# A change to a kernel

A Trainium2 kernel in Tile. Each change is traced through the code before it is run; then its result is given, and at the end why.

## The inputs

From the reference program:

~~~python
D_MODEL = 1024
BATCH = 1
SEQ = 2048
DEPTH = 1
HEAD_DIM = 64
N_HEADS_A = 8
N_KV_A = 2
GROUP_A = N_HEADS_A // N_KV_A
WINDOW_A = 128
N_HEADS_B = 8
DILATED_PATTERNS = ((128, 1), (512, 4), (2048, 16))
WIDTH_A = N_HEADS_A * HEAD_DIM
WIDTH_B = N_HEADS_B * HEAD_DIM
D_MIX = WIDTH_A + WIDTH_B
KV_WIDTH_A = N_KV_A * HEAD_DIM
D_IN_PROJ = WIDTH_A + 2 * KV_WIDTH_A + 3 * WIDTH_B
N_BIAS_HEADS = N_HEADS_A + N_HEADS_B
NUM_BUCKETS = 32
MAX_DISTANCE = 1024
D_FF = 4 * D_MODEL
PLE_DIM = 256
EPS = 1e-6
NEG = -1e30
kernel_name = "hybrid_wingqa_dilated_sandwich_layer"
_drawn_inputs = setup_inputs
def setup_inputs(seed: int = 0) -> dict:
    key = jax.random.key(seed)
    ks = jax.random.split(key, 20)
    nrm = lambda k, shape, scale: (jax.random.normal(k, shape, jnp.float32) * scale)
    gain = lambda k, n: 1.0 + nrm(k, (DEPTH, n), 0.02)
    return {
        "x": nrm(ks[0], (BATCH, SEQ, D_MODEL), 1.0),
        "p": nrm(ks[1], (DEPTH, BATCH, SEQ, PLE_DIM), 1.0),
        "rel_bias_table": nrm(ks[2], (NUM_BUCKETS, N_BIAS_HEADS), 0.5),
        "g_pre_mix": gain(ks[3], D_MODEL),
        "w_in": nrm(ks[4], (DEPTH, D_MODEL, D_IN_PROJ), D_MODEL ** -0.5),
        "sink_a": nrm(ks[5], (DEPTH, N_HEADS_A), 0.5),
        "g_out_a": gain(ks[6], WIDTH_A),
        "g_out_b": gain(ks[7], WIDTH_B),
        "w_o": nrm(ks[8], (DEPTH, D_MIX, D_MODEL), D_MIX ** -0.5),
        "g_post_mix": gain(ks[9], D_MODEL),
        "g_pre_mlp": gain(ks[10], D_MODEL),
        "w_up": nrm(ks[11], (DEPTH, D_MODEL, D_FF), D_MODEL ** -0.5),
        "w_down": nrm(ks[12], (DEPTH, D_FF, D_MODEL), D_FF ** -0.5),
        "g_post_mlp": gain(ks[13], D_MODEL),
        "w_ple_proj": nrm(ks[14], (DEPTH, PLE_DIM, D_MODEL), PLE_DIM ** -0.5),
        "w_ple_gate": nrm(ks[15], (DEPTH, D_MODEL, D_MODEL), D_MODEL ** -0.5),
        "b_ple_gate": nrm(ks[16], (DEPTH, D_MODEL), 0.02),
        "g_post_ple": gain(ks[17], D_MODEL),
    }
def setup_inputs(seed=0):
    import zlib
    import numpy as np
    out = dict(_drawn_inputs(seed))
    spreads = {}
    factors = {'sink_a': 8.0,
     'g_out_a': 21.637,
     'g_out_b': 22.469,
     'g_post_mix': 11.269,
     'g_pre_mlp': 15.962,
     'g_post_mlp': 18.641,
     'b_ple_gate': 29.97,
     'g_post_ple': 25.605}
    for name, (base, spread) in spreads.items():
        noise = np.random.default_rng([zlib.crc32(name.encode()), seed]).standard_normal(out[name].shape)
        drawn = base * np.exp(spread * noise) if base else spread * noise
        out[name] = __import__('jax').numpy.asarray(drawn.astype(out[name].dtype))
    for name, factor in factors.items():
        out[name] = (out[name] * factor).astype(out[name].dtype)
    return out
~~~

## The kernel

This version passes the check below. Parts that the changes do not touch are left out, as marked.

~~~python
import itertools
import math
from contextlib import ExitStack
import numpy as np
import concourse.bacc as _bacc
import concourse.bass as bass
import concourse.tile as tile
from concourse import mybir
from concourse.bass_utils import run_bass_kernel_spmd
F32 = mybir.dt.float32
F32R = mybir.dt.float32r
AF = mybir.ActivationFunctionType
ALU = mybir.AluOpType
PSUM = bass.MemoryType.PSUM
DRAM = bass.MemoryType.DRAM
D = 1024
S = 2048
# ... lines 18 to 30 left out
def _bucket(rel):
    half, max_exact = 16, 8
# ... lines 33 to 44 left out
    for i, (dil, half) in enumerate(((1, 128), (1, 64), (4, 64), (16, 64))):
# ... lines 46 to 49 left out
def layer(ctx, tc, a, out):
    nc = tc.nc
    pe, act, dve, pool, sp = nc.tensor, nc.scalar, nc.vector, nc.gpsimd, nc.sync
# ... lines 53 to 63 left out
    dram = ctx.enter_context(tc.tile_pool(name="dram", bufs=1, space=DRAM))
    cst = ctx.enter_context(tc.tile_pool(name="cst", bufs=1, reuse_waits="tile"))
# ... lines 66 to 74 left out
    hd = dram.tile([S, D], F32, name="hd")
# ... lines 76 to 81 left out
    ident = cst.tile([128, 128], F32, name="ident")
# ... lines 83 to 98 left out
        r = sml.tile([128, 1], F32, name="rstd", tag="rstd")
# ... lines 100 to 103 left out
        act.activation(junk, src, AF.Square, scale=1.0 / 32.0, accum_out=ms)
# ... lines 105 to 109 left out
        act.activation(hi, src, AF.Copy, scale=g)
        dve.scalar_tensor_tensor(lo, src, g, hi.bitcast(F32), op0=ALU.mult, op1=ALU.subtract)
    def mm3(ps, n, lh, ll, rh, rl):
        for k in range(n):
            pe.matmul(ps, lh(k), rh(k), start=k == 0, stop=False)
            pe.matmul(ps, lh(k), rl(k), start=False, stop=False)
            pe.matmul(ps, ll(k), rh(k), start=False, stop=k == n - 1)
# ... lines 117 to 139 left out
    def mm3_pieces(ps, n, lh, ll, rh, rl, per=2):
        for k in range(n):
            pe.matmul(ps, lh(k), rh(k), start=k == 0, stop=False)
            pe.matmul(ps, lh(k), rl(k), start=False, stop=False)
            pe.matmul(ps, ll(k), rh(k), start=False, stop=k == n - 1)
            if k % per == per - 1:
                yield
    def run(gen):
        for _ in gen:
            pass
    stage = ExitStack()
    keep_ = ExitStack()
    ox = keep_.enter_context(tc.tile_pool(name="ox", bufs=4, side="right", reuse_waits="tile"))
    sg = keep_.enter_context(tc.tile_pool(name="sg", bufs=2, side="right", reuse_waits="tile"))
    raws = keep_.enter_context(tc.tile_pool(name="raws", bufs=2, side="right", reuse_waits="tile"))
    wcp = stage.enter_context(tc.tile_pool(name="wcp", bufs=2, side="right", reuse_waits="tile"))
    u23 = ExitStack()
    up23 = u23.enter_context(tc.tile_pool(name="up23", bufs=1, side="right", reuse_waits="tile"))
# ... lines 158 to 160 left out
    for tb in range(4):
        p_ = up01 if tb < 2 else up23
        u.append((p_.tile([128, 8, 512], F32R, name=f"uhi{tb}"), p_.tile([128, 8, 512], F32R, name=f"ulo{tb}")))
# ... lines 164 to 176 left out
        ps = psm.tile([128, 512], F32, name="psm", tag="psm")
        yield from mm3_pieces(ps, 8, lambda k: w[:, 0, k], lambda k: w[:, 1, k], lambda k: uh[:, k], lambda k: ul[:, k])
        t = sg.tile([128, 512], F32, name="sgt", tag="sgt")
# ... lines 180 to 184 left out
            t = sg.tile([128, 512], F32, name="sgt", tag="sgt")
# ... lines 186 to 200 left out
    with ExitStack() as st:
        pst = st.enter_context(tc.tile_pool(name="pst", bufs=3, space=PSUM, reuse_waits="tile"))
        psm = st.enter_context(tc.tile_pool(name="psm", bufs=5, space=PSUM, reuse_waits="tile"))
        with ExitStack() as st1:
            w1 = st1.enter_context(tc.tile_pool(name="w1", bufs=2, side="right", reuse_waits="tile"))
            xp = st1.enter_context(tc.tile_pool(name="xp", bufs=3, side="right", reuse_waits="tile"))
# ... lines 207 to 214 left out
                    r = sml.tile([128, 1], F32, name="rstd", tag="rstd")
# ... lines 216 to 229 left out
            for tb in range(4):
                for n in range(4):
                    if tb == 0 and n < 3:
                        c, pl = ((VA0, w1), (0, wcp), (128, wcp))[n]
# ... lines 234 to 238 left out
        with ExitStack() as st1:
            tp = st1.enter_context(tc.tile_pool(name="tp", bufs=1, side="right", reuse_waits="tile"))
# ... lines 241 to 257 left out
        with ExitStack() as st1:
            wvp = st1.enter_context(tc.tile_pool(name="wvp", bufs=1, side="right", reuse_waits="tile"))
# ... lines 260 to 268 left out
                ps = psm.tile([128, 512], F32, name="psm", tag="psm")
                mm3(ps, 8, lambda k: uh[:, k, ts_], lambda k: ul[:, k, ts_], lambda k: wv[:, 0, k], lambda k: wv[:, 1, k])
                t = sg.tile([128, 512], F32, name="sgt", tag="sgt")
# ... lines 272 to 274 left out
        qp = att_a.enter_context(tc.tile_pool(name="qp", bufs=2, side="right", reuse_waits="tile"))
        kp = att_a.enter_context(tc.tile_pool(name="kp", bufs=1, side="right", reuse_waits="tile"))
# ... lines 277 to 299 left out
    psm = att_ps.enter_context(tc.tile_pool(name="psm", bufs=2, space=PSUM, reuse_waits="tile"))
# ... lines 301 to 304 left out
    ordered.enter_context(tc.manual_schedule(engines=set(ORDERED)))
# ... lines 306 to 343 left out
        for hh in range(2):
# ... lines 345 to 352 left out
    clock, todo = [0], {}
    def later(dt, fn):
        todo.setdefault(clock[0] + dt, []).append(fn)
    def tick():
        while clock[0] in todo:
# ... lines 358 to 378 left out
    with ExitStack() as st:
        ap2 = st.enter_context(tc.tile_pool(name="ap2", bufs=1, reuse_waits="tile"))
        ep = st.enter_context(tc.tile_pool(name="ep", bufs=4, reuse_waits="tile"))
        pp = st.enter_context(tc.tile_pool(name="pp", bufs=4, reuse_waits="tile"))
        bp = st.enter_context(tc.tile_pool(name="bp", bufs=2, reuse_waits="tile"))
# ... lines 384 to 394 left out
        for hh in range(2):
# ... lines 396 to 410 left out
        def a_item(pair, n):
# ... lines 412 to 424 left out
                ps = box["ps"] = [ps_s.tile([128, 512], F32, name="ps_s", tag="ps_s") for _ in range(2)]
# ... lines 426 to 444 left out
            def turn():
                box["et"] = []
                for hh in range(2):
                    pt = ps_t.tile([128, 4, 128], F32, name="pt", tag="pt")
                    for kb in range(nb):
                        pe.transpose(pt[:, kb, :], box["e"][:, hh, off + 128 * kb : off + 128 * kb + 128], ident)
                    et = pp.tile([128, 3, 128], F32, name="et", tag="et")
                    if hh:
                        act.activation(et[:, 0:nb], pt[:, 0:nb], AF.Copy)
                    else:
                        dve.tensor_copy(et[:, 0:nb], pt[:, 0:nb])
                    box["et"].append(et)
# ... lines 457 to 490 left out
        for _ in range(5):
# ... lines 492 to 512 left out
    def load_o(pl, opl, otag, pst, tag, src, t):
        o = opl.tile([128, 4, 128], F32, name="o", tag=otag)
        sp.dma_start(o, src[:, 128 * t : 128 * t + 128].rearrange("(c p) s -> p c s", p=128))
        def halves():
# ... lines 517 to 520 left out
            pool.tensor_tensor(o[:, 0:2], o[:, 0:2], o[:, 2:4], op=ALU.add)
            pool.tensor_tensor(o[:, 0], o[:, 0], o[:, 1], op=ALU.add)
            return oh_, ol_
        def norm():
# ... lines 525 to 527 left out
            dve.tensor_scalar(ms, ps, 1.0 / 512.0, EPS, op0=ALU.mult, op1=ALU.add)
# ... lines 529 to 532 left out
    def load_wo_k(pl, tag, bufs, kk):
        raw = raws.tile([128, 1024], F32, name="wraw", tag="wraw")
        sp.dma_start(raw, w_o[:, kk, :])
        def halves():
            w = pl.tile([128, 2, 8, 128], F32R, name="wo", tag=tag, bufs=bufs).rearrange("p t k n -> p t (k n)")
# ... lines 538 to 540 left out
    def load_wo(grp, to):
        def part(k):
            if k < 4:
                halves = load_wo_k(*((wcp, "wc", 2) if k < 2 else (wop, f"wo{k}", 1)), 4 * grp + k)
                later(2, lambda: (to.append(halves()), part(k + 1)))
        part(0)
    def load_wo_first(to):
        def part(k):
            halves = load_wo_k(*((wcp, "wc", 2) if k < 2 else (wop, f"wo{k}", 1)), k)
            later(4, lambda: to.append(halves()))
        for k, dt in enumerate((0, 0, 4, 5)):
            later(dt, lambda k=k: part(k))
    A1 = [0, 8, 112, 120] + [8 * c - 4 for c in range(1, 16)]
    wopx = ExitStack()
    wop = wopx.enter_context(tc.tile_pool(name="wop", bufs=2, side="right", reuse_waits="tile"))
    oms = [ox.tile([128, 512], F32, name="om", tag="rl") for _ in range(4)]
    with ExitStack() as st:
        bm = st.enter_context(tc.tile_pool(name="bm", bufs=1, reuse_waits="tile"))
        ep = st.enter_context(tc.tile_pool(name="ep", bufs=3, reuse_waits="tile"))
        pp = st.enter_context(tc.tile_pool(name="pp", bufs=2, reuse_waits="tile"))
        bp = st.enter_context(tc.tile_pool(name="bp", bufs=1, reuse_waits="tile"))
        xp = st.enter_context(tc.tile_pool(name="xp", bufs=1, side="right", reuse_waits="tile"))
# ... lines 563 to 566 left out
        def load_bias(pair, i, texts=None):
# ... lines 568 to 577 left out
            def part(hh):
                text, b = texts[hh] if texts else load_text(i, 2 * pair + hh), bs[hh]
                later(0 if texts else 2, lambda: copies(text, b))
            for hh in range(2):
                bs.append(bp.tile([128, 3, 256], F32, name=f"b{i}", tag=f"b{i}{hh}"))
                later(hh, lambda hh=hh: part(hh))
# ... lines 584 to 590 left out
        def load_sel():
            def part(hf):
                raw = raws.tile([32, S // 2], F32, name="sraw", tag="wraw")
                sp.dma_start(raw, a["sel"][:, hf * S // 2 : (hf + 1) * S // 2])
                later(4, lambda: act.activation(sel[:, hf * S // 2 : (hf + 1) * S // 2], raw, AF.Copy))
            part(0)
            part(1)
        def b_item(pair, p, bank, half):
# ... lines 599 to 601 left out
            first_ = bank == 0 and half == 0
            last_ = bank == 3 and half == 1
            def place(j):
                q, qn, kk, v = box["q"], box["qn"], box["k"], box["vt"]
# ... lines 606 to 620 left out
                rs = slice(128 * r, 128 * r + 128)
                return q[:, rs], kk[:, rs], None, [v[:, r]]
            def scores():
                if first_ and p == 2:
                    if pair == 0:
                        st_b["v"][0, 0] = load_v(0, 0)
                        st_b["b"][0, 0] = load_bias(0, 1, st_b["text"])
                        later(2, lambda: load_wo_first(st_b["wa"]))
                        later(10, lambda: st_b["b"].update({(0, 1): load_bias(0, 2)}))
                        later(12, lambda: st_b["v"].update({(0, 1): load_v(0, 1)}))
                        later(18, load_sel)
# ... lines 632 to 634 left out
                    for hf in range(2):
                        natural(st_b["qn"], st_b["q"][:, hf * S // 2 : (hf + 1) * S // 2], hf, pool.tensor_copy)
                if first_ and p == 0 and pair < 3:
                    st_b["k"][pair + 1] = load_k(pair + 1)
                box.update(q=st_b["q"], qn=st_b["qn"], k=st_b["k"][pair], vt=st_b["v"][pair, p], tm=st_b["tm"], dn=st_b["dn"])
                ps = box["ps"] = [ps_s.tile([128, 512], F32, name="ps_s", tag="ps_s") for _ in range(2)]
                box["at"] = [place(2 * half + jj) for jj in range(2)]
                for jj, (lq, rk, var, vc) in enumerate(box["at"]):
# ... lines 643 to 646 left out
            def probs():
                e = box["e"] = ep.tile([128, 2, 512], F32, name="e", tag="e")
                bs = st_b["b"][pair, p]
                for hh in range(2):
                    for jj, (lq, rk, var, vc) in enumerate(box["at"]):
                        j = 2 * half + jj
# ... lines 653 to 655 left out
                        dve.tensor_tensor_reduce(ej, box["ps"][hh][:, 256 * jj : 256 * jj + w],
                                                 bs[hh] if p == 2 else bs[hh][:, var], scale=1.0, scalar=3.0e38,
                                                 op0=ALU.add, op1=ALU.min, accum_out=tm)
                        act.activation(ej, ej, AF.Exp, bias=tm, scale=-1.0, accum_out=box["dn"][p][:, i : i + 1])
                if last_ and pair < 3:
                    st_b["b"][pair + 1, p] = load_b3(pair + 1) if p == 2 else load_bias(pair + 1, p + 1)
            def turn():
                box["et"] = []
                for hh in range(2):
                    pt = ps_t.tile([128, 512], F32, name="pt", tag="pt")
                    for jj in range(2):
                        for c in range(nch):
                            s0 = 128 * (nch * jj + c)
                            pe.transpose(pt[:, s0 : s0 + 128],
                                         box["e"][:, hh, 256 * jj + 128 * c : 256 * jj + 128 * c + 128], ident)
                    et = pp.tile([128, 512], F32, name="et", tag="et")
                    dve.tensor_copy(et[:, 0 : 2 * w], pt[:, 0 : 2 * w])
                    box["et"].append(et)
                if last_ and p == 1:
                    mixers.append(mix(pair, box["tm"], box["dn"]))
            def values():
                if half == 0:
                    st_b["po"] = ps_o.tile([128, 512], F32, name="po", tag="po")
                po = st_b["po"]
                for jj, (lq, rk, var, vc) in enumerate(box["at"]):
                    j = 2 * half + jj
# ... lines 682 to 686 left out
                if half == 1:
                    opt = ops_[:, op_of(pair, p)]
                    if p == 0:
                        ov = views(opt, 0)[:, :, 32 * bank : 32 * bank + 32].rearrange("p r (j a) -> p r j a", j=4)
                        act.activation(ov, po.rearrange("p (j a r) -> p r j a", j=4, r=R), AF.Copy)
                    elif p == 1:
                        ov = views(opt, 1)[:, :, bank, :].rearrange("p b (m a) -> p b m a", m=4)
                        act.activation(ov, po.rearrange("p (m a b) -> p b m a", m=4, b=4), AF.Copy)
                    else:
                        act.activation(opt[:, 512 * bank : 512 * bank + 512], po, AF.Copy)
                if last_ and pair < 3:
                    st_b["v"][pair + 1, p] = load_v(pair + 1, p)
            return scores, probs, turn, values
        def mix(pair, tms, dns):
# ... lines 701 to 704 left out
            for kind, srcs in enumerate((tms, dns)):
                px = ps_t.tile([32, 3, 128], F32, name="px", tag="pt")
                for p in range(3):
                    pe.transpose(px[:, p, :], srcs[p], ident)
                tr = xp.tile([32, 2, 128], F32, name="tr", tag=f"tr{kind}")
                act.activation(tr[:, 0, :].rearrange("n (r a) -> n r a", r=R),
                               px[:, 0, :].rearrange("n (a r) -> n r a", r=R), AF.Copy)
                act.activation(tr[:, 1, :].rearrange("n (b a) -> n b a", b=4),
                               px[:, 1, :].rearrange("n (a b) -> n b a", b=4), AF.Copy)
                act.activation(sv[:, kind, s2, :], px[:, 2, :], AF.Copy)
# ... lines 715 to 720 left out
            yield
            yield
# ... lines 723 to 728 left out
            yield
            wd = sv[:, 1, :, :]
            dve.tensor_mul(wd, wt, wd)
            z = xp.tile([32, 128], F32, name="z", tag="mn")
            dve.tensor_add(z, wd[:, 0, :], wd[:, 1, :])
            dve.tensor_add(z, z, wd[:, 2, :])
            rz = xp.tile([32, 128], F32, name="rz", tag="rz")
            dve.reciprocal(rz, z)
# ... lines 737 to 745 stand in the diff
                    ps = ps_s.tile([128, 512], F32, name="cps", tag="ps_s")
                    for c, st_, sp_ in ((ch, True, False), (cl, False, True)):
                        pe.matmul(ps[:, 0:384], sel[:, 128 * r : 128 * r + 128], c.rearrange("n k a -> n (k a)"),
                                  start=st_, stop=sp_)
                    ov = ops_[:, lo_ : lo_ + 3, 128 * r : 128 * r + 128]
                    dve.tensor_tensor(ov, ov, ps[:, 0:384].rearrange("p (k n) -> p k n", k=3), op=ALU.mult)
                hs = slice(256 * rr, 256 * rr + 256)
                om = oms[rr // 2][:, 256 * (rr % 2) : 256 * (rr % 2) + 256]
                pool.tensor_tensor(om, ops_[:, lo_, hs], ops_[:, lo_ + 1, hs], op=ALU.add)
                pool.tensor_tensor(om, om, ops_[:, lo_ + 2, hs], op=ALU.add)
# ... lines 756 to 762 stand in the diff
            halves, norm = load_o(wop, raws, "wraw", ps_t, "pt", oad, 0)
            yield
            yield
            oh_, ol_ = halves()
            yield
            for t in range(16):
                ro = norm()
                for hf in range(2):
                    cs = slice(512 * hf, 512 * hf + 512)
                    ps = psm.tile([128, 512], F32, name="psm", tag="psm")
                    for n, _ in enumerate(mm3_pieces(ps, 4, lambda k: oh_[:, k, :], lambda k: ol_[:, k, :],
                                                     lambda k: wa[k][0][:, cs], lambda k: wa[k][1][:, cs])):
                        if t < 15:
                            if hf == 0 and n == 0:
                                halves, norm = load_o(wop, raws, "wraw", ps_t, "pt", oad, t + 1)
                            if hf == 1 and n == 0:
                                nxt = halves()
                        if n == 0:
                            yield
                    mx = sg.tile([128, 512], F32, name="sgt", tag="sgt")
                    act.activation(mx, ps, AF.Copy, scale=ro)
                    act.dma_start(mad[128 * t : 128 * t + 128, cs], mx)
                    yield
                if t < 15:
                    oh_, ol_ = nxt
        def ple():
            pw = [pl.tile([128, S], F32R, name="pw", tag=tag).rearrange("p (k n) -> p k n", k=2)
                  for pl, tag in ((bpre, "bk"), (bpre, "bq"))]
            raw = bpre.tile([128, 2, D], F32, name="wraw", tag="v2")
            sp.dma_start(raw, w_pr)
            for _ in range(4):
                yield
            for k in range(2):
                act.activation(pw[0][:, k], raw[:, k], AF.Copy)
                yield
                dve.tensor_sub(pw[1][:, k], raw[:, k], pw[0][:, k].bitcast(F32))
            p_ts = []
            for pl, tag, t0 in ((bm, "v0", 0), (bpre, "v2", 8)):
                p_t = pl.tile([128, 8, PLE], F32, name="p_t", tag=tag)
                sp.dma_start(p_t, p_v[t0 : t0 + 8].rearrange("r a d -> a r d"))
                p_ts += [p_t[:, r, :] for r in range(8)]
            for _ in range(3):
                yield
# ... lines 806 to 811 left out
            yield
            for t in range(16):
                ph_, pl_ = cur
                for hf in range(2):
                    cs = slice(512 * hf, 512 * hf + 512)
                    ps = psm.tile([128, 512], F32, name="psm", tag="psm")
                    mm3(ps, 2, lambda k: ph_[:, k, :], lambda k: pl_[:, k, :], lambda k: pw[0][:, k, cs],
# ... lines 819 to 827 stand in the diff
        st_b["wa"], st_b["wb"] = [], []
        fill1, fill2 = wo_first(), ple()
        def advance():
            for m in list(mixers):
                if next(m, 0) == 0:
# ... lines 833 to 845 left out
        c_box = [{} for _ in c_order]
# ... lines 847 to 850 left out
        def c_split(n):
# ... lines 852 to 856 left out
            pool.tensor_tensor(o[:, 0:2], o[:, 0:2], o[:, 2:4], op=ALU.add)
            c_box[n]["o"] = oh_, ol_
        def c_norm(n):
# ... lines 860 to 863 left out
            dve.tensor_scalar(ms, ps, 1.0 / 512.0, EPS, op0=ALU.mult, op1=ALU.add)
            ro = c_box[n]["ro"] = sml.tile([128, 1], F32, name="ro", tag="ro")
            pool.tensor_tensor(ro, ms, nhalf, op=ALU.pow)
        def schedule_c(lead):
            for n in range(16):
                later(lead + 2 * n - 4, lambda n=n: c_load(n))
                later(lead + 2 * n - 2, lambda n=n: c_split(n))
        pipe = Pipe(feed_b, ((0, 0), (1, 0), (3, 3), (2, 2)))
        pipe.push([b_item(pair, p, bank, half) for pair in range(4) for p in (2, 0, 1) for bank in range(4)
                   for half in range(2)])
        pipe.drain()
# ... lines 875 to 886 stand in the diff
    attb.close()
    att_ps.close()
    mlp = ExitStack()
    vtp = mlp.enter_context(tc.tile_pool(name="vtp", bufs=1, reuse_waits="tile"))
    mlp1 = ExitStack()
    acp = mlp1.enter_context(tc.tile_pool(name="acp", bufs=1, reuse_waits="tile"))
    mlp2 = ExitStack()
    fus = [mlp2.enter_context(tc.tile_pool(name=f"fu{i}", bufs=1, reuse_waits="tile")) for i in range(2)]
    ru = mlp2.enter_context(tc.tile_pool(name="ru", bufs=1, reuse_waits="tile"))
    psu = mlp2.enter_context(tc.tile_pool(name="psu", bufs=2, space=PSUM, reuse_waits="tile"))
    psd = mlp2.enter_context(tc.tile_pool(name="psd", bufs=1, space=PSUM, reuse_waits="tile"))
    psy = mlp2.enter_context(tc.tile_pool(name="psy", bufs=2, space=PSUM, reuse_waits="tile"))
    mlp2.enter_context(tc.manual_schedule(engines=set(ORDERED)))
    def new_vt(i):
        return [vtp.tile([128, 8, 512], F32R, name=f"vt{i}{j}", tag=f"vt{i}{j}") for j in range(2)]
    vt = [new_vt(0), new_vt(1)]
    def acc_tile(t):
        return acp.tile([128, D], F32, name=f"acc{t}", tag=f"acc{t}")
    cx = ExitStack()
# ... lines 906 to 908 left out
    gb = [acp.tile([128, D], F32, name="gb", tag="gb")]
    sp.dma_start(gb[0], bcast(a["g_post_mix"], D))
    gm = cg.tile([128, D], F32, name="gm")
    junk = cg.tile([128, D], F32, name="junk")
    sp.dma_start(gm, bcast(a["g_pre_mlp"], D))
    def rstd_pool(ms):
        r = sml.tile([128, 1], F32, name="rstd", tag="rstd")
        pool.tensor_scalar(r, ms, EPS, 1.0, op0=ALU.add, op1=ALU.mult)
        pool.tensor_tensor(r, r, nhalf, op=ALU.pow)
        return r
    def c_tile(n, t, box):
# ... lines 920 to 925 stand in the diff
        def fetch_x():
            box["xt"] = cp.tile([128, D], F32, name="xt", tag="xt")
            sp.dma_start(box["xt"], x_v[t])
        def half(hf):
            oh_, ol_ = box["o"]
            ps = box["ps", hf] = psd.tile([128, 512], F32, name="psd", tag=f"psd{(2 * n + hf) % 3}")
            mm3(ps, 4, lambda k: oh_[:, k, :], lambda k: ol_[:, k, :], lambda k: wb[k][0][:, cs[hf]],
                lambda k: wb[k][1][:, cs[hf]])
        def scaled(hf):
            m = box["mx"][:, cs[hf]]
            dve.scalar_tensor_tensor(m, box["ps", hf], box["ro"], m, op0=ALU.mult, op1=ALU.add)
        def rms_(key):
            ms = sml.tile([128, 1], F32, name="ms", tag="ms")
            act.activation(junk, box["mx"], AF.Square, scale=1.0 / 32.0, accum_out=ms)
            box[key] = rstd_pool(ms)
        def norm1():
            dve.scalar_tensor_tensor(box["mx"], box["mx"], box["r1"], gb[0], op0=ALU.mult, op1=ALU.mult)
        def add():
            dve.tensor_add(box["mx"], box["mx"], box["xt"])
        def keep():
# ... lines 946 to 952 stand in the diff
            ps = psy.tile([128, 4, 128], F32, name="pst", tag="psy")
            for k in range(4):
                pe.transpose(ps[:, k, :], box["vn"][:, 512 * h + 128 * k : 512 * h + 128 * k + 128], ident)
            if tb < 2:
                vh, vl = vt[tb]
                act.activation(vh[:, ks, ts_], ps, AF.Copy)
                later(1, lambda: dve.tensor_sub(vl[:, ks, ts_], ps, vh[:, ks, ts_].bitcast(F32)))
                return
            vs = sg.tile([128, 4, 128], F32, name="vs", tag="sgt")
# ... lines 962 to 968 stand in the diff
    for n, t in enumerate(c_order):
        steps, half = c_tile(n, t, c_box[n])
        halves_.append(half)
        for dt, fns in steps.items():
            for fn in fns:
                later(max(0, 2 * n + dt), fn)
    def pair_of(pl, tag, src, to):
        hl = [pl.tile([128, 512], F32R, name=tag + n, tag=tag + n) for n in "hl"]
        act.activation(hl[0], src, AF.Copy)
        later(1, lambda: dve.tensor_sub(hl[1], src, hl[0].bitcast(F32)))
        to.append(hl)
# ... lines 980 to 984 left out
    def up_weights(ahead=3):
        g = ups["next"]
        ups.update(next=g + 1, live=ups["live"] + 1, busy=1)
        raw = ru.tile([128, 8, 128], F32, name="upraw", tag="upraw")
        sp.dma_start(raw, w_up[:, :, 128 * (g % 32) : 128 * (g % 32) + 128])
        hl = upw[g] = []
        def hi(q):
            if q == 0:
                hl.extend(fus[g % 3].tile([128, 8, 128], F32R, name="up" + n, tag="up" + n) for n in "hl")
            act.activation(hl[0][:, 4 * q : 4 * q + 4], raw[:, 4 * q : 4 * q + 4], AF.Copy)
        def lo(q):
            dve.tensor_sub(hl[1][:, 4 * q : 4 * q + 4], raw[:, 4 * q : 4 * q + 4], hl[0][:, 4 * q : 4 * q + 4].bitcast(F32))
            ups["busy"] = 1 - q
        for q in range(2):
            later(ahead + 2 * q, lambda q=q: hi(q))
            later(ahead + 1 + 2 * q, lambda q=q: lo(q))
# ... lines 1001 to 1003 left out
    def reload(i, half):
        vt[i] = new_vt(i)
        def load(q):
            for j in range(2):
                sp.dma_start(vt[i][j][:, 2 * q : 2 * q + 2].bitcast(F32), spl[half][i][:, j, 2 * q : 2 * q + 2])
        for q in range(4):
            later(1 + q, lambda q=q: load(q))
    def split_job(half, i, k, at):
        box = {}
        def fetch():
            box["raw"] = vr.tile([128, 512], F32, name="vraw", tag="vraw")
            sp.dma_start(box["raw"], w_g[:, k, 512 * i : 512 * i + 512] if half else vsp[i, :, k])
        def high():
            box["hl"] = vr.tile([128, 2, 512], F32R, name="vhl", tag="vraw")
            act.activation(box["hl"][:, 0], box["raw"], AF.Copy)
        def low():
            dve.tensor_sub(box["hl"][:, 1], box["raw"], box["hl"][:, 0].bitcast(F32))
        def store():
# ... lines 1022 to 1028 stand in the diff
            sp.dma_start(box["y"], yd[128 * t : 128 * t + 128, :])
            box["h"] = vr.tile([128, D], F32, name="h1", tag="vraw")
            sp.dma_start(box["h"], hd[128 * t : 128 * t + 128, :])
        def squares(hf):
            if hf == 0:
                box["ms"] = sml.tile([128, 2], F32, name="ms2", tag="ms2")
            junk = sg.tile([128, 512], F32, name="dmp", tag="sgt")
            act.activation(junk, box["y"][:, 512 * hf : 512 * hf + 512], AF.Square, scale=1.0 / 32.0,
                           accum_out=box["ms"][:, hf : hf + 1])
        def rstd():
            v = sml.tile([128, 1], F32, name="var", tag="var")
            pool.tensor_scalar(v, box["ms"][:, 0:1], EPS, 1.0, op0=ALU.add, op1=ALU.mult)
            pool.tensor_tensor(v, v, box["ms"][:, 1:2], op=ALU.add)
            r = box["r"] = sml.tile([128, 1], F32, name="rstd", tag="rstd")
            pool.tensor_tensor(r, v, nhalf, op=ALU.pow)
        def scale(hf):
            c = slice(512 * hf, 512 * hf + 512)
            dve.scalar_tensor_tensor(box["y"][:, c], box["y"][:, c], box["r"], gb[0][:, c], op0=ALU.mult, op1=ALU.mult)
        def add(hf):
            c = slice(512 * hf, 512 * hf + 512)
# ... lines 1049 to 1057 stand in the diff
        t, s = {}, {}
        def loads():
            for f in range(2):
                raw = raws.tile([128, D], F32, name="dnraw", tag="wraw")
                sp.dma_start(raw, w_dn[:, 2 * fc + f, :])
                t[f, 0], t[f, 1] = raw[:, 0:512], raw[:, 512:1024]
        def set_(d, n, fn):
            d[n] = fn()
        at(6, loads)
        at(14, lambda: set_(t, 1, lambda: combo(t[0, 1], t[0, 0], ALU.subtract)))
        at(15, lambda: set_(t, 2, lambda: combo(t[1, 1], t[1], ALU.subtract)))
        at(16, lambda: set_(t, 3, lambda: combo(t[1, 1], t[0, 1], ALU.subtract)))
        at(17, lambda: set_(t, 4, lambda: combo(t[1, 0], t[2], ALU.subtract)))
        at(28, lambda: set_(s, 1, lambda: combo(x[0, 1], x[1, 1], ALU.add)))
        at(29, lambda: set_(s, 2, lambda: combo(s[1], x[0, 0], ALU.subtract)))
        at(31, lambda: set_(s, 3, lambda: combo(x[0, 0], x[0, 1], ALU.subtract)))
        at(36, lambda: set_(s, 4, lambda: combo(x[1, 0], s[2], ALU.subtract)))
        for dt, d, key in ((18, t, (0, 0)), (20, t, (1, 0)), (24, t, 2), (28, t, 1), (32, t, (1, 1)), (36, t, 3), (40, t, 4)):
            at(dt, lambda d=d, key=key: pair_of(fd, "dn", d[key], ws))
        for dt, d, key in ((20, x, (0, 0)), (24, x, (1, 0)), (31, s, 2), (33, s, 1), (38, s, 4), (41, s, 3), (46, x, (1, 1))):
            at(dt, lambda d=d, key=key: pair_of(ap_, "a", d[key], xs))
    def up(half, fc, x):
        edge = (half, fc) in ((0, 0), (0, 15), (1, 0), (1, 15))
        seen = {}
        for f, i in ((0, 0), (1, 0), (0, 1), (1, 1)) if edge else ((0, 0), (0, 1), (1, 0), (1, 1)):
            g = 32 * half + 2 * fc + f
            uh, ul = upw[g]
            ps = psu.tile([128, 512], F32, name="psu", tag="psu")
            yield from mm3_pieces(ps, 8, lambda k: uh[:, k], lambda k: ul[:, k], lambda k: vt[i][0][:, k, :],
                                  lambda k: vt[i][1][:, k, :], 1)
            if i == 1:
                ups["live"] -= 1
            rl = x[f, i] = ox.tile([128, 512], F32, name="rl", tag="rl")
            act.activation(rl, ps, AF.Relu)
            act.activation(rl, rl, AF.Square)
            if fc == 15 and f == 1:
                reload(i, half)
    def down(fc, xs, ws, accs):
        banks = [psd.tile([128, 512], F32, name="psd", tag=f"psd{j}") for j in range(4)]
        ys = {}
        def piece(n, ps, j, start, dst, first):
            (xh, xl), (wh, wl) = xs[n], ws[n]
            js = slice(128 * j, 128 * j + 128)
# ... lines 1101 to 1103 left out
            if first and fc == 0:
                act.activation(t, ps, AF.Copy)
            elif n == 1:
                d = sg.tile([128, 512], F32, name="dmp", tag="sgt")
                act.activation(d, ps, AF.Copy)
                pool.tensor_tensor(t, t, d, op=ALU.add)
# ... lines 1110 to 1115 left out
        for j in range(4):
            piece(0, banks[j], j, True, 0, True)
            yield
        for j in range(4):
            piece(1, y(1, j), j, True, 0, False)
            yield
        for j in range(4):
            piece(2, banks[j], j, False, 1, True)
            yield
        for n, j in ((3, 0), (3, 1), (4, 0), (4, 1), (3, 2), (3, 3), (4, 2), (4, 3)):
            piece(n, y(n, j), j, n == 3, *((3, True) if n == 3 else (1, False)))
            yield
        for j in range(4):
            piece(5, banks[j], j, False, 3, False)
            yield
        for j in range(4):
            piece(6, banks[j], j, False, 2, True)
            yield
    def post(half, accs, t, pl, jl, run_):
        r16 = 8 * half + t
        acc, box = accs[t], {}
        def fetch():
            box["h"] = pl.tile([128, D], F32, name="h1", tag="vraw")
            sp.dma_start(box["h"], hd[128 * r16 : 128 * r16 + 128, :])
        def squares():
            ms = box["ms"] = sml.tile([128, 2], F32, name="ms2", tag="ms2")
            for hf in range(2):
                junk = jl.tile([128, 512], F32, name="dmp", tag="sgt")
                act.activation(junk, acc[:, 512 * hf : 512 * hf + 512], AF.Square, scale=1.0 / 32.0,
                               accum_out=ms[:, hf : hf + 1])
        def rstd():
# ... lines 1147 to 1149 left out
        def scale():
            dve.scalar_tensor_tensor(acc, acc, box["r"], gb[0], op0=ALU.mult, op1=ALU.mult)
        def add():
            pool.tensor_tensor(box["h"], box["h"], acc, op=ALU.add)
            sp.dma_start(hd[128 * r16 : 128 * r16 + 128, :], box["h"])
        for n, fn in enumerate((fetch, squares, rstd, scale, add)):
            run_(n and n + 2, fn)
    xs, ws, x = [], [], {}
    work = (xs, ws)
    u0, done = up(0, 0, x), 0
    for s in range(E_):
        n, hf = s // 2, s % 2
        if hf == 0:
            c_norm(n)
        halves_[n](hf)
# ... lines 1165 to 1168 left out
        if s >= 19:
            next(u0)
            done += 1
        tick()
    wopx.close()
    stage.close()
    with ExitStack() as st:
        stack = [st]
# ... lines 1177 to 1184 stand in the diff
                    next(u0)
                    done += 1
            if done == 32:
                run(u0)
            feed_up()
            tick()
        cx.close()
# ... lines 1192 to 1210 stand in the diff
            if n == 12:
                gb[0] = acp.tile([128, D], F32, name="gb", tag="gb")
                sp.dma_start(gb[0], bcast(a["g_post_mlp"], D))
            d = down(fc, *work, accs)
            u = None
            if n < 31:
                x, xs, ws = {}, [], []
# ... lines 1218 to 1227 stand in the diff
                    run(u)
                feed_up()
                tick()
# ... lines 1231 to 1240 stand in the diff
        psm = st.enter_context(tc.tile_pool(name="psm", bufs=5, space=PSUM, reuse_waits="tile"))
        gp = wp.tile([128, D], F32, name="gp")
        bb = wp.tile([128, D], F32, name="bb")
        def d_item(t):
            box = {}
            def s1():
                h = hp.tile([128, D], F32, name="h2", tag="h2", bufs=3)
                sp.dma_start(h, hd[128 * t : 128 * t + 128, :])
                pl = hp.tile([128, D], F32, name="pl", tag="pl", bufs=3)
                sp.dma_start(pl, pled[128 * t : 128 * t + 128, :])
                if t == 1:
                    sp.dma_start(bb, bcast(a["b_ple_gate"], D))
# ... lines 1253 to 1258 stand in the diff
                box.update(hh=hh_, hl=hl_)
            def s3():
                y = hp.tile([128, D], F32, name="y", tag="y")
                if t == 15:
# ... lines 1263 to 1271 stand in the diff
                    if t == 15:
                        act.activation(box["pl"][:, cs], y[:, cs], AF.Square, scale=1.0 / 32.0, accum_out=ms[:, hf : hf + 1])
                        dve.tensor_mul(y[:, cs], y[:, cs], gp[:, cs])
                if t < 15:
                    r = rms(y, box["pl"])
                    dve.scalar_tensor_tensor(y, y, r, gp, op0=ALU.mult, op1=ALU.mult)
                    dve.tensor_add(y, y, box["h"])
                    sp.dma_start(out_v[t], y)
                else:
# ... lines 1281 to 1283 left out
                    for cs in (slice(0, 512), slice(512, 1024)):
                        dve.scalar_tensor_tensor(y[:, cs], y[:, cs], r, box["h"][:, cs], op0=ALU.mult, op1=ALU.add)
                        sp.dma_start(out_v[t][:, cs], y[:, cs])
            def s0():
                if t < 8:
# ... lines 1289 to 1294 stand in the diff
         "g_pre_mlp", "w_up", "w_down", "g_post_mlp", "w_ple_proj", "w_ple_gate", "b_ple_gate", "g_post_ple")
ORDERED = (mybir.EngineType.PE, mybir.EngineType.Activation, mybir.EngineType.DVE, mybir.EngineType.Pool, mybir.EngineType.SP)
def kernel(**inputs):
    onehot, mask, sel = _constants()
    arrays = {n: np.ascontiguousarray(np.asarray(inputs[n])) for n in NAMES}
# ... lines 1300 to 1302 left out
    arrays["ident"] = np.eye(128, dtype=np.float32)
# ... lines 1304 to 1308 left out
    out = nc.dram_tensor("out_0_dram", (1, S, D), F32, kind="ExternalOutput").ap()
    with tile.TileContext(nc, schedule_with_timeline_sim=True) as tc, ExitStack() as ctx:
# ... lines 1311 to 1313 left out
~~~

## The check

Each version is built for the chip and then run in the instruction-level simulator with its race detector on. The run must end, and the outputs must be finite and agree with the reference within bounds. A version can fail by a data race, a semaphore race, a deadlock, NaN or inf, wrong values, a read of memory that it has not written, or a refusal by the build. The simulator fills memory that was never written with NaN and refuses most reads of bytes that still belong to an earlier tile. Tile gives a tile its slot at its first write; tiles of one tag take their slots in the order in which the code first writes them, while other ready work may be reordered; a deadlock over slots is found when the kernel is built.

## Change 1, to the kernel above

~~~diff
--- before.py
+++ after.py
@@ -737,9 +737,11 @@
             dve.tensor_mul(wt, wt, rz.unsqueeze(1).to_broadcast([32, 3, 128]))
             wr = xp.tile([32, 2, 3, 128], F32R, name="wr", tag="sv")
             ch, cl = wr[:, 0], wr[:, 1]
+            yield
             act.activation(ch, wt, AF.Copy)
             yield
             dve.tensor_sub(cl, wt, ch.bitcast(F32))
+            yield
             order = range(8) if pair < 3 else (0, 1, 4, 5, 2, 3, 6, 7)
             for n, rr in enumerate(order):
                 for r in (2 * rr, 2 * rr + 1):
@@ -756,7 +758,7 @@
                 if n % 2 == 1:
                     qt = rr // 2
                     later(2, lambda qt=qt: sp.dma_start(obd[qt][128 * pair : 128 * pair + 128, :], oms[qt]))
-                if n != 6 or pair == 3:
+                if n not in (2, 4, 6) or pair == 3:
                     yield
         def wo_first():
             wa = st_b["wa"]
@@ -819,9 +821,9 @@
                         lambda k: pw[1][:, k, cs])
                     if hf == 0 and t < 15:
                         cur = prep(t + 1)
-                    if 2 * t + hf == 8:
+                    if 2 * t + hf == 3:
                         big = bm.tile([128, 8, 512], F32, name="pst", tag="v1")
-                    mx = big[:, (2 * t + hf) % 8] if t >= 4 else sg.tile([128, 512], F32, name="sgt", tag="sgt")
+                    mx = big[:, (2 * t + hf) % 8] if 2 * t + hf >= 3 else sg.tile([128, 512], F32, name="sgt", tag="sgt")
                     act.activation(mx, ps, AF.Copy)
                     act.dma_start(pled[128 * t : 128 * t + 128, cs], mx)
                     yield
@@ -875,12 +877,14 @@
         loops = 0
         while mixers:
             advance()
-            for _ in range(3 if loops < 3 else 2):
+            for _ in range(2):
                 next(fill2, None)
+            if loops == 10:
+                schedule_c(4)
+                start = clock[0] + 4
             loops += 1
             tick()
-        schedule_c(4)
-        for _ in range(4):
+        while clock[0] < start:
             next(fill2, None)
             tick()
         run(fill2)
@@ -920,6 +924,7 @@
         tb, j = t // 4, t % 4
         ts_ = slice(128 * j, 128 * j + 128)
         cs = [slice(0, 512), slice(512, 1024)]
+        late = {14: 3, 15: 5}.get(n, 0)
         def fetch():
             box["mx"] = acc_tile(3 + n % 5)
             sp.dma_start(box["mx"], mad[128 * t : 128 * t + 128, :])
@@ -946,7 +951,7 @@
             sp.dma_start(hd[128 * t : 128 * t + 128, :], box["mx"])
             rms_("r2")
         def norm2():
-            box["vn"] = acc_tile(n % 3 if n < 15 else 5)
+            box["vn"] = acc_tile(n % 3 if n < 14 else n - 10)
             dve.scalar_tensor_tensor(box["vn"], box["mx"], box["r2"], gm, op0=ALU.mult, op1=ALU.mult)
         def turn(h):
             ks = slice(4 * h, 4 * h + 4)
@@ -962,7 +967,7 @@
             act.activation(vs, ps, AF.Copy)
             sp.dma_start(vsp[tb - 2, :, ks, ts_], vs)
         return {-2: [fetch], 2: [fetch_x, lambda: scaled(1)], 1: [lambda: scaled(0)], 3: [lambda: rms_("r1")],
-                4: [norm1], 5: [add], 6: [keep], 7: [norm2], 8: [lambda: turn(0)], 9: [lambda: turn(1)]}, half
+                4: [norm1], 5: [add], 6: [keep], 7: [norm2], 8 + late: [lambda: turn(0)], 9 + late: [lambda: turn(1)]}, half
     E_ = 32
     FIRST = {6: 17, 14: 21, 15: 22, 16: 23, 17: 24, 18: 21, 20: 23, 24: 25}
     halves_ = []
@@ -1022,7 +1027,7 @@
             sp.dma_start(spl[half][i][:, :, k], box["hl"].bitcast(F32))
         for dt, fn in ((0, fetch), (6, high), (7, low), (9, store)):
             later(at + dt, fn)
-    def post_job(t, at):
+    def post_job(t):
         box = {}
         def fetch():
             box["y"] = vr.tile([128, D], F32, name="y1", tag="vraw")
@@ -1049,9 +1054,9 @@
             dve.tensor_add(box["y"][:, c], box["y"][:, c], box["h"][:, c])
         def keep():
             sp.dma_start(hd[128 * t : 128 * t + 128, :], box["y"])
-        for dt, fn in ((0, fetch), (6, lambda: squares(0)), (7, lambda: squares(1)), (8, rstd), (10, lambda: scale(0)),
-                       (11, lambda: scale(1)), (12, lambda: add(0)), (13, lambda: add(1)), (14, keep)):
-            later(at + dt, fn)
+        for dt, fn in ((0, fetch), (8, lambda: squares(0)), (9, lambda: squares(1)), (10, rstd), (15, lambda: scale(0)),
+                       (17, lambda: scale(1)), (20, lambda: add(0)), (23, lambda: add(1)), (24, keep)):
+            later(dt, fn)
     def prepare(fc, x, xs, ws, first=None):
         def at(dt, fn):
             later(first[0] + first[1].get(dt, dt) if first else dt, fn)
@@ -1177,8 +1182,9 @@
         def right(name, bufs=1):
             return (stack[-1]).enter_context(tc.tile_pool(name=name, bufs=bufs, side="right", reuse_waits="tile"))
         stack.append(st.enter_context(ExitStack()))
+        fus.append(right("fu2"))
+        stack.append(st.enter_context(ExitStack()))
         tp, fd, ap_ = right("tp", 6), right("fd", 4), right("ap_", 3)
-        fus.append(right("fu2"))
         while done < 32:
             for _ in range(2):
                 if done < 32:
@@ -1192,19 +1198,51 @@
         mlp3 = ExitStack()
         vr = mlp3.enter_context(tc.tile_pool(name="vr", bufs=2, reuse_waits="tile"))
         jobs = [[(i, k) for i in range(2) for k in range(8)] for _ in range(2)]
+        heads = {}
+        def gate_load():
+            for t in range(3):
+                h = ru.tile([128, D], F32, name="h0", tag="upraw") if t == 2 else vr.tile([128, D], F32, name="h0", tag="vraw")
+                sp.dma_start(h, hd[128 * t : 128 * t + 128, :])
+                heads[t] = [h]
+        def gate_turn(t, g):
+            pl = fus[t]
+            if g == 0:
+                heads[t] += [pl.tile([128, 8, 128], F32R, name="h" + c, tag="up" + c) for c in "hl"]
+            h, hi, lo = heads[t]
+            ps = psu.tile([128, 4, 128], F32, name="psu", tag="psu")
+            for k in range(4):
+                pe.transpose(ps[:, k, :], h[:, 512 * g + 128 * k : 512 * g + 128 * k + 128], ident)
+            ks = slice(4 * g, 4 * g + 4)
+            act.activation(hi[:, ks], ps, AF.Copy)
+            low = lambda: dve.tensor_sub(lo[:, ks], ps, hi[:, ks].bitcast(F32))
+            if t < 2:
+                later(1, low)
+            else:
+                low()
+        def gate_first():
+            for hf in range(2):
+                for t in range(2):
+                    _, hi, lo = heads[t]
+                    ps = psu.tile([128, 512], F32, name="psu", tag="psu")
+                    yield from mm3_pieces(ps, 8, lambda k: hi[:, k, :], lambda k: lo[:, k, :], lambda k: vt[hf][0][:, k, :],
+                                          lambda k: vt[hf][1][:, k, :], 1)
+                    y = heads[t, hf] = ox.tile([128, 512], F32, name="y0", tag="rl")
+                    act.activation(y, ps, AF.Copy)
+                if hf == 0:
+                    gate_turn(2, 0)
+                    gate_turn(2, 1)
         for n in range(32):
             half, fc = n // 16, n % 16
             if fc == 0:
                 accs = [acc_tile(t) for t in range(8)]
             if 1 <= n < 15:
-                for at in ((0, 14) if n < 3 else (0,)):
+                for at in ((0, 10) if n < 3 else (0,)):
                     split_job(0, *jobs[0].pop(0), at)
-            if 17 <= n < 30:
-                if n < 25:
-                    post_job(n - 17, 0)
-                for at in ((16,) if n < 20 else (0, 14) if n >= 25 else (16,)):
-                    if jobs[1]:
-                        split_job(1, *jobs[1].pop(0), at)
+            if 17 <= n < 25:
+                post_job(n - 17)
+            for at in (0, 9, 17) if n == 16 or 25 <= n < 30 else ():
+                if jobs[1]:
+                    split_job(1, *jobs[1].pop(0), at)
             if n == 15:
                 for t in range(8):
                     later(20 + (t // 2 if t < 4 else t), lambda t=t, accs=accs: sp.dma_start(yd[128 * t : 128 * t + 128, :], accs[t]))
@@ -1218,10 +1256,16 @@
                 work = (xs, ws)
                 prepare((n + 1) % 16, x, xs, ws)
                 u = up((n + 1) // 16, (n + 1) % 16, x)
+            if n == 30:
+                later(20, gate_load)
+            if n == 31:
+                u = gate_first()
             done = 0
             for m in range(28):
                 next(d)
-                while u and done < (m + 1) * 32 // 28:
+                if n == 31 and m < 4:
+                    gate_turn(m // 2, m % 2)
+                while u and done < ((m + 1) * 32 // 28 if n < 31 else (m - 3) * 32 // 24):
                     next(u)
                     done += 1
                 if u and m == 27:
@@ -1231,10 +1275,9 @@
         while todo:
             tick()
         pending = (1, accs)
-        stack[1].close()
+        stack[2].close()
         mlp3.close()
         mlp2.close()
-        keep_.close()
         hp = st.enter_context(tc.tile_pool(name="hp", bufs=2, reuse_waits="tile"))
         wp = st.enter_context(tc.tile_pool(name="wp", bufs=1, reuse_waits="tile"))
         pst = st.enter_context(tc.tile_pool(name="pst", bufs=3, space=PSUM, reuse_waits="tile"))
@@ -1253,6 +1296,9 @@
                     sp.dma_start(gp, bcast(a["g_post_ple"], D))
                 box.update(h=h, pl=pl)
             def s2():
+                if t < 3:
+                    box.update(hh=heads[t][1], hl=heads[t][2])
+                    return
                 hh_ = hp.tile([128, 8, 128], F32R, name="hh_", tag="hh_")
                 hl_ = hp.tile([128, 8, 128], F32R, name="hl_", tag="hl_")
                 transpose_tile(box["h"], 8, hh_, hl_, pst, "pst")
@@ -1263,9 +1309,12 @@
                     ms = sml.tile([128, 2], F32, name="ms2", tag="ms2")
                 for hf in range(2):
                     cs = slice(512 * hf, 512 * hf + 512)
-                    ps = psm.tile([128, 512], F32, name="psm", tag="psm")
-                    mm3(ps, 8, lambda k: box["hh"][:, k, :], lambda k: box["hl"][:, k, :],
-                        lambda k: vt[hf][0][:, k, :], lambda k: vt[hf][1][:, k, :])
+                    if t < 2:
+                        ps = heads[t, hf]
+                    else:
+                        ps = psm.tile([128, 512], F32, name="psm", tag="psm")
+                        mm3(ps, 8, lambda k: box["hh"][:, k, :], lambda k: box["hl"][:, k, :],
+                            lambda k: vt[hf][0][:, k, :], lambda k: vt[hf][1][:, k, :])
                     dve.tensor_add(y[:, cs], ps, bb[:, cs])
                     act.activation(y[:, cs], y[:, cs], AF.Sigmoid)
                     dve.tensor_mul(y[:, cs], y[:, cs], box["pl"][:, cs])
@@ -1289,6 +1338,8 @@
                     post(*pending, t, hp, hp, lambda _, fn: fn())
             return s1, s2, lambda: (s3(), s0())
         run_items([d_item(t) for t in range(16)], lag2=1, lag3=2)
+        stack[1].close()
+        keep_.close()
     mlp1.close()
     mlp.close()
 NAMES = ("x", "p", "rel_bias_table", "g_pre_mix", "w_in", "sink_a", "g_out_a", "g_out_b", "w_o", "g_post_mix",
~~~

### Trace

1. The hunks, in order.
 - `mix`: two added yields; the yields after n = 2 and 4 go for pairs 0 to 2.
 - `ple`: `big` (pool bm, tag v1) is taken at store 3, not 8.
 - Mixer loop: two fill steps per trip; `schedule_c(4)` moves to trip 10 and sets `start`.
 - `c_tile`: turns of n = 14, 15 are late by 3 and 5; `vn` uses acc4, acc5.
 - `post_job`: longer delays, no `at`.
 - `fu2` opens below tp, fd, ap_.
 - New `heads`, `gate_load`, `gate_turn`, `gate_first`: vr, ru, fus, psu and ox slots. Split jobs move.
 - Tail: `stack[2].close()` replaces `stack[1].close()`; `keep_` stays open; `s2` and `s3` use `heads`.

2. `mix`. For pairs below 3, two yields are added and two removed, so the length holds. Pair 3 gains two. `wr` still follows `wt`'s last multiply, and `cl` still follows `ch`. Nothing is reordered inside the generator.

3. `ple`. Is v1 still wanted at store 3? v1 should hold the p = 1 values, the last pattern in `(2, 0, 1)`. `ple` passes 4 + 2 + 3 + 1 printed yields before its t loop, and the printed `next(fill2, None)` calls follow `pipe.drain()`. The slices run 3, 4, ... 7, 0, ... to 31 % 8 = 7, all within 8; a slice's rewrite after eight stores is an ordinary tracked hazard. Lines 833 to 845, which could start fill2 earlier, are left out.

4. Can `start` stay unset, or can c_load(0) be emitted before its `obd` store? Pair 3 has at least 2 + 1 + 3 printed yields and then 8. With u unseen yields and c steps consumed during the drain, the loop makes about 15 + u - c trips, so trip 10 exists unless c is large. The qt 0 store is queued after n = 1, at trip 7 + u - c, and emitted at 9 + u - c; c_load(0) is emitted at clock 10. With u = 0 and c = 1 that is 8 before 10, and the loop ends at clock 14, exactly `start`. The qt 1 store, after n = 5, comes near clock 12; a fifth load comes at 18. The order holds for small u - c. `c_load`, its tags and `c_order` are left out.

5. Late turns. n = 14 turns at 28 + 11 = 39 and 40; n = 15 at 30 + 13 = 43 and 44. The E_ loop ticks 0 to 31. With `done` at 13, 19 steps remain, two a tick, so ten more ticks reach 41, and then `cx.close()`. Do turns 43 and 44 touch cx? They use psy, `vn` in acp, ident, sg and vsp. The user of `gm`, norm2, runs at 37. This closes by the pools named.

6. Does the late `vn` block `accs`? acc4's earlier owner is n = 11 (3 + 11 % 5 = 4), done with norm2 at 29; `vn` for 14 is written at 35. acc5's is n = 12, done at 31; `vn` for 15 is written at 37. Main loop n = 0 has tick 42 at m = 0, so the turns on acc5 are emitted at m = 1 and 2. Piece 0 accumulates into the first token half, acc0 to acc3; acc4 and acc5 are first written at m >= 8. Readers precede new owners, so no slot cycle forms. The vsp stores at 44 also precede the first split_job fetch at n = 1.

7. vr with two slots. At n = 16 the jobs start at 0, 9 and 17. Job 2 fetches at 9, after job 1's store in the same tick's list. Job 3 fetches at 17: job 2's raw was last read at 16, and its vhl is stored at 18, before job 3's `high` at 23. The last store is at 26, under 28. post_job runs 0 to 24, also under 28. The count: jobs[0] has 2 + 2 + 12 = 16; jobs[1] has 3 at n = 16, 12 at 25 to 28, then 1 at 29, so 16. All `spl[1]` is stored before up(1, 15) calls `reload` at n = 30.

8. gate_load runs at n = 30, tick 20. hd tiles 0 to 2 were finalised by post_job at n = 17 to 19. vr is free after n = 29's store at 9. upraw last held g = 63, which up(1, 15) starts reading at step 9, near m = 7, so its splits are already emitted. 4 KiB matches 4 KiB.

9. gate_turn at n = 31, m = 0 to 3, writes fus[0] and fus[1], whose last weights g = 63 and 61 were read by n = 30's `run(u)`. psu has two slots: m = 2 reuses m = 0's, whose `low` was emitted at tick m = 1. gate_first's first tile, at m = 4, reuses m = 2's, whose `low` came at tick 3. Its second, at m = 10, follows m = 3's `low` at tick 4. fus[2], g = 62, is free for t = 2, and that `low` is immediate. Every operand is one ACT, DVE or PE access to one PSUM bank; GpSimd is not involved.

10. vt[1]'s reload is queued at the end of n = 30 and emitted early in n = 31. gate_first has 4 x 8 = 32 yields; `(27 - 3) * 32 // 24` = 32. hf = 1 begins with step 17, at m = 16. So the loads are emitted first.

11. ox, four slots still held by x of fc 15. y0 tiles are written at steps 9, 17, 25 and in the final run: m = 10, 16, 22, 27. Readers of x[0,0] end at offset 31, m = 3; x[1,0] at 36, m = 8; x[0,1] at 31; x[1,1] at 46, m = 18, plus the subtraction at 19. Each owner is done before its slot is wanted.

12. Tail. `mlp2.close()` frees fus[0] and fus[1]; does `s3` read them? For t < 2 it takes `heads[t, hf]`, in ox, still open. For t = 2 it takes fus[2], held by stack[1]. Both close after run_items, with fu2 above keep_ on the right. `tensor_add` now has two SBUF inputs starting at the same partition, which is legal for VectorE. The residual still comes from `s1`.

13. Space in the tail, in KiB: vt 64, acp 36, hp 12 + 12 + 8 + 8 + 8 + 8 + 4 = 60, wp 8, ox, sg and raws 20, fu2 8: 196. The MLP phase: 64 + 36 + fus 24 + ru 4 + vr 8 + 20 + tp 12 + fd 16 + ap_ 12 = 196. That equals a phase that already fits beside the same constants. The Trainium skill's SBUF page gives about 208 KiB usable. PSUM stays at 3 + 5 banks.

14. No printed line yields a fault. The riskiest access is the early c_load beside the unfinished mixer, closed by the store emitted before the load at 10, with unseen lines around it. Next is y0 in ox, closed by the reader at m = 19 against m = 27. The forecast is a pass.

Verdict before the run: it passes the check (chance of passing: 77 in 100).

### Result

The version passed the check. It also gave the right result on a Trainium2 chip.

## Why change 1 passed

A near version deadlocked:

~~~text
DeadlockException: Deadlock detected!
Tile psu_23300 (needed by I-23301, InstMatmult from kernel.py::142) is waiting for a slot of tag 'psu' (without tag= or offset=, a tile's tag is its name) of pool 'psu' (bufs=2); all of that tag's slots are held by psu_23288, psu_23294.
Tile ah_23324 (needed by I-23326, InstActivation from kernel.py::982) is waiting for a slot of tag 'ah' (without tag= or offset=, a tile's tag is its name) of pool 'ap_' (bufs=3); all of that tag's slots are held by ah_23163, ah_23224, ah_23257.
If the tiles on a line above must be live at the same time, raise bufs= for their tag or give some of them another tag.
[cut]
~~~

From that version to this one:

~~~diff
--- before.py
+++ after.py
@@ -1215,5 +1215,9 @@
             ks = slice(4 * g, 4 * g + 4)
             act.activation(hi[:, ks], ps, AF.Copy)
-            later(1, lambda: dve.tensor_sub(lo[:, ks], ps, hi[:, ks].bitcast(F32)))
+            low = lambda: dve.tensor_sub(lo[:, ks], ps, hi[:, ks].bitcast(F32))
+            if t < 2:
+                later(1, low)
+            else:
+                low()
         def gate_first():
             for hf in range(2):
~~~

The riskiest place is the `psu` tag, with two slots, at n = 31, m = 16. There `gate_first` starts step 17. In one `next(u)` it runs `gate_turn(2, 0)` and `gate_turn(2, 1)`, which take both slots. It then takes a third tile for hf = 1 and issues its first matmuls before yielding. A slot is freed only once every reader of the old tile is done, and here that includes `low`.

In this version `low()` is called at once for t = 2, so both DVE reads are emitted before the third tile's first matmul.

The near version used `later(1, ...)`, so both reads came in m = 17's tick, after m = 17's `next(d)`. Its message fits: psu_23300 is needed by matmul I-23301, while psu_23288 and psu_23294 hold all slots. Likely DVE reaches a `down` accumulate first, and that waits on a matmul queued on PE behind I-23301; those accumulate lines are left out and the message names no DVE instruction. The `ah` line is the likely follow-on: ACT waits for slots whose readers are later PE matmuls.

For t < 2 the delay is harmless. The turns come one per m, and each `low` is emitted at least one tick before its slot is wanted again: ticks 1, 2 and 3 for slots wanted at m = 2, 3 and 4, and tick 4 for the slot wanted at m = 10. The rule comes from the slot semantics and the message.

The trace in hindsight. Step 9 decided it. It checked the two slots for m = 0 to 4 and m = 10 correctly, and noted "that `low` is immediate". It did not walk m = 16, where three `psu` tiles follow one another in one step, so the line that matters was read but not tied to its risk. One false detail in step 9: weights "g = 63 and 61 were read by n = 30's `run(u)`"; 61 belongs to up(1, 14), read in n = 29, which is earlier still. The other numbers recount correctly. Steps 3 and 4 rested on left-out lines (833 to 845, `c_load`), step 6 on the left-out `acc` mapping. The pass settles those doubts for the simulator, and the chip run gave the right result.

To carry over. When a generator step under `manual_schedule` takes as many tiles of a tag as it has slots and then asks for one more, check that the last reader of at least one earlier tile is emitted before the new tile's first write, not deferred to a later tick.
